# A change to a kernel

A Trainium2 kernel in Tile for eight cores. Each change is traced through the code before it is run; then its result is given, and at the end why.

## The inputs

From the reference program:

~~~python
D_MODEL = 1024
BATCH = 1
SEQ = 1024
DEPTH = 1
N_MIXERS = 3
RMS_EPS = 1e-6
BLOCK = 128
NEG = -1e30
SWA_HEAD_DIM = 64
SWA_HEADS = D_MODEL // SWA_HEAD_DIM
SWA_KV_HEADS = SWA_HEADS // 8
SWA_GROUP = SWA_HEADS // SWA_KV_HEADS
WINDOW = 128
SB_HEAD_DIM = 64
SB_HEADS = D_MODEL // SB_HEAD_DIM
RET_QK_DIM = 256
RET_HEADS = D_MODEL // RET_QK_DIM
RET_V_DIM = 2 * RET_QK_DIM
D_FF = 4 * D_MODEL
N_A = len(range(0, DEPTH, N_MIXERS))
N_B = len(range(1, DEPTH, N_MIXERS))
N_C = len(range(2, DEPTH, N_MIXERS))
kernel_name = "hybrid_swa_stickbreak_retnet_trunk"
_drawn_inputs = setup_float32
def setup_float32(seed: int = 0) -> dict:
    key = jax.random.key(0)
    ks = jax.random.split(key, 16)
    def dense(k, shape):
        return jax.random.normal(k, shape, jnp.float32) * (shape[-2] ** -0.5)
    def gain(k, shape):
        return 1.0 + 0.02 * jax.random.normal(k, shape, jnp.float32)
    swa_qkv_dim = (SWA_HEADS + 2 * SWA_KV_HEADS) * SWA_HEAD_DIM
    ret_in_dim = 2 * RET_HEADS * RET_QK_DIM + 2 * RET_HEADS * RET_V_DIM
    return {
        "x": jax.random.normal(ks[0], (BATCH, SEQ, D_MODEL), jnp.float32),
        "attn_norm": gain(ks[1], (DEPTH, D_MODEL)),
        "mlp_norm": gain(ks[2], (DEPTH, D_MODEL)),
        "final_norm": gain(ks[3], (D_MODEL,)),
        "swa_w_qkv": dense(ks[4], (N_A, D_MODEL, swa_qkv_dim)),
        "swa_sinks": 0.5 * jax.random.normal(ks[5], (N_A, SWA_HEADS), jnp.float32),
        "swa_w_o": dense(ks[6], (N_A, SWA_HEADS * SWA_HEAD_DIM, D_MODEL)),
        "sb_w_qkv": dense(ks[7], (N_B, D_MODEL, 3 * SB_HEADS * SB_HEAD_DIM)),
        "sb_w_o": dense(ks[8], (N_B, SB_HEADS * SB_HEAD_DIM, D_MODEL)),
        "ret_w_in": dense(ks[9], (N_C, D_MODEL, ret_in_dim)),
        "ret_w_o": dense(ks[10], (N_C, RET_HEADS * RET_V_DIM, D_MODEL)),
        "mlp_w_up": dense(ks[11], (DEPTH, D_MODEL, D_FF)),
        "mlp_w_down": dense(ks[12], (DEPTH, D_FF, D_MODEL)),
    }
def setup_float32(seed=0):
    import zlib
    import numpy as np
    out = dict(_drawn_inputs(seed))
    spreads = {}
    factors = {'attn_norm': 5.903, 'mlp_norm': 8.462, 'final_norm': 26.979, 'swa_sinks': 82.082}
    for name, (base, spread) in spreads.items():
        noise = np.random.default_rng([zlib.crc32(name.encode()), seed]).standard_normal(out[name].shape)
        drawn = base * np.exp(spread * noise) if base else spread * noise
        out[name] = __import__('jax').numpy.asarray(drawn.astype(out[name].dtype))
    for name, factor in factors.items():
        out[name] = (out[name] * factor).astype(out[name].dtype)
    return out
def setup_inputs():
    return {k: jnp.asarray(v).astype(jnp.bfloat16) for k, v in setup_float32(0).items()}
~~~

## The kernel

This version passes the check below. Lines that stand in the diff are not repeated here, as marked.

~~~python
import numpy as np
import concourse.bass as bass
import concourse.tile as tile
from concourse import mybir
from concourse.libnrt import PhysicalAddress, get_dma_mask_from_physical, logical_to_physical_core_id
from concourse.masks import make_identity
F32 = mybir.dt.float32
BF = mybir.dt.bfloat16
HF = mybir.dt.float16
ACT = mybir.ActivationFunctionType
ALU = mybir.AluOpType
ENG = mybir.EngineType
BIG = 1e30
EPS = 1e-6
def input_shard_spec():
    quad = ("core_b", "hbm")
    return {
        "x": (None, ("core_a", "core_b", "hbm"), None),
        "mlp_w_up": (None, None, quad),
        "mlp_w_down": (None, None, quad),
        "final_norm": (quad,),
    }
def _target(arm, rank):
    lg = arm.logical - arm.logical % 8 + rank
    phys = logical_to_physical_core_id(lg, arm.node_id_4, trn_type="TRN2")
    pa = PhysicalAddress.from_phys(phys)
    return pa.rid, pa.pnc, get_dma_mask_from_physical(arm.pa.phys, phys)
def _pick(mask, n, skip=0):
    e = [i for i in range(16) if mask >> i & 1][skip:skip + n]
    assert len(e) == n
    return sum(1 << i for i in e)
# ... lines 32 to 38 stand in the diff
    with (
        tc.tile_pool(name="w", bufs=1) as wp,
        tc.tile_pool(name="sb", bufs=1) as sb,
# ... lines 42 to 49 stand in the diff
        hrw = sb.tile([128, 4, 129], F32, name="hr")
        aS = sb.tile([128, 4, 2, 4, 128], BF, name="aS")
        aA = [sb.tile([128, 4, 2, 4, 128], BF, name=f"aA{t}") for t in range(4)]
        ysw = [sb.tile([128, 129], F32, name=f"ys{t}") for t in range(4)]
# ... lines 54 to 61 stand in the diff
            sems=13,
        ) as cc:
            s_kv, s_h, s_hr, s_a, s_y = cc.sems[0], cc.sems[1:4], cc.sems[4], cc.sems[5:9], cc.sems[9:13]
            def arms():
                for arm in tc.SwitchCoreId([ENG.Pool], n=256):
                    yield arm, arm.logical % 8
            def send(arm, src, dsts, mask):
                return bass.RemoteDMATransfer(
                    dma_engine_mask=mask,
                    srcs=[bass.Src(src)],
# ... lines 72 to 249 stand in the diff
                        for arm, r in arms():
# ... lines 251 to 279 stand in the diff
~~~

## The check

Each version is built for the chip and then run in the instruction-level simulator with its race detector on. The run must end, and the outputs must be finite and agree with the reference within bounds. A version can fail by a data race, a semaphore race, a deadlock, NaN or inf, wrong values, a read of memory that it has not written, or a refusal by the build. The simulator fills memory that was never written with NaN and refuses most reads of bytes that still belong to an earlier tile. Tile gives a tile its slot at its first write; tiles of one tag take their slots in the order in which the code first writes them, while other ready work may be reordered; a deadlock over slots is found when the kernel is built. The race detector takes semaphore waits and drains, with what follows from them, as order. Queue order serves between TensorE's matmuls and transposes, except in the row-tile case below; on another engine it does not order a compute instruction's write after an earlier compute instruction's read, whatever the distance. It also counts as data races, when nothing orders them, two engines on one PSUM bank and 32-partition quadrant, reads included; two matmuls from different row tiles of one tiling mode into one bank and quadrant; and two Pool instructions in which different Q7 cores both read or both write the same 16 partitions, the cores being counted from each operand's start partition. A wait on an engine's compute instruction covers its earlier compute instructions. Most reads of SBUF or PSUM bytes last written under another tensor's name are refused, padding included.

## Change 1, to the kernel above

~~~diff
--- before.py
+++ after.py
@@ -32,7 +32,6 @@
 def kernel(tc, ins, outs):
     nc = tc.nc
     x, out = ins["x"], outs[0]
-    pid_a = nc.scalar.partition_id()
     tbl = np.zeros((8, 128, 1), np.float32)
     tbl[0] = -BIG
     flag_d = nc.inline_tensor(tbl.reshape(8 * 128, 1), name="first_block_flag")
@@ -42,8 +41,28 @@
         tc.tile_pool(name="wk", bufs=2) as wk,
         tc.tile_pool(name="ps", bufs=2, space=bass.MemoryType.PSUM) as ps,
     ):
-        kvs = sb.tile([128, 2, 128], HF, name="kvs")
-        kvp = sb.tile([128, 2, 128], HF, name="kvp")
+        zz = sb.tile([128, 128], BF, name="zz")
+        nc.vector.memset(zz[:], 0.0)
+        xo = sb.tile([128, 1024], BF, name="xo")
+        nc.sync.dma_start(out=xo[:], in_=x[0])
+        wq_d = ins["swa_w_qkv"][0].rearrange("(k p) n -> p k n", p=128)
+        wkv = wp.tile([128, 8, 256], BF, name="wkv")
+        nc.sync.dma_start(out=wkv[:], in_=wq_d[:, :, 1024:1280])
+        wq = [wp.tile([128, 8, 256], BF, name=f"wq{j}") for j in range(4)]
+        for j in range(2):
+            nc.sync.dma_start(out=wq[j][:], in_=wq_d[:, :, 256 * j:256 * j + 256])
+        warm = sb.tile([128, 1], F32, name="warm")
+        nc.scalar.activation(out=warm[:], in_=zz[:, 0:1], func=ACT.Square)
+        gAM = sb.tile([16, 128], BF, name="gAM")
+        nc.scalar.dma_start(out=gAM[0:8, :], in_=ins["attn_norm"][0, :].rearrange("(k p) -> k p", p=128))
+        pid_a = nc.scalar.partition_id()
+        flag = sb.tile([128, 1], F32, name="flag")
+        nc.scalar.dma_start(out=flag[:], in_=flag_d[bass.ds(pid_a * 128, 128), :])
+        nc.scalar.dma_start(out=gAM[8:16, :], in_=ins["mlp_norm"][0, :].rearrange("(k p) -> k p", p=128))
+        snk = sb.tile([128, 16], BF, name="snk")
+        nc.scalar.dma_start(out=snk[:], in_=ins["swa_sinks"][0:1, :].to_broadcast([128, 16]))
+        kvs = sb.tile([128, 258], HF, name="kvs")
+        kvp = sb.tile([128, 258], HF, name="kvp")
         hTo = sb.tile([128, 8, 128], BF, name="hTo")
         hTr = [sb.tile([128, 8, 128], BF, name=f"hT{j}") for j in range(1, 4)]
         hxw = sb.tile([128, 4, 129], F32, name="hx")
@@ -54,8 +73,6 @@
         ybw = [sb.tile([128, 2, 4, 129], F32, name=f"yb{t}") for t in range(4)]
         hx, hr = hxw[:].bitcast(BF), hrw[:].bitcast(BF)
         ys, yb = [t[:].bitcast(BF) for t in ysw], [t[:].bitcast(BF) for t in ybw]
-        for t in ybw:
-            nc.vector.memset(t[:], 1.0)
         with tc.collective(
             replica_groups=[list(range(8))],
             shared_outs=[kvp[:], *[t[:] for t in hTr], hrw[:], *[t[:] for t in aA], *[t[:] for t in ybw]],
@@ -72,178 +89,240 @@
                     dsts=[bass.Dst(ap, rid=_target(arm, r)[0], pnc=_target(arm, r)[1], write_sem=s.sem) for r, ap, s in dsts],
                     alu_op=bass.HOSTGEN_ALU_COPY,
                 )
-            xo = sb.tile([128, 1024], BF, name="xo")
-            nc.sync.dma_start(out=xo[:], in_=x[0])
-            wqkv = wp.tile([128, 8, 1280], BF, name="wqkv")
-            wq_d = ins["swa_w_qkv"][0].rearrange("(k p) n -> p k n", p=128)
-            nc.sync.dma_start(out=wqkv[:, :, 1024:1280], in_=wq_d[:, :, 1024:1280])
-            for j in range(4):
-                nc.sync.dma_start(out=wqkv[:, :, 256 * j:256 * j + 256], in_=wq_d[:, :, 256 * j:256 * j + 256])
-            wo = wp.tile([128, 8, 1024], BF, name="wo")
-            wo_d = ins["swa_w_o"][0].rearrange("(k p) n -> p k n", p=128)
-            for j in range(2):
-                nc.sync.dma_start(out=wo[:, :, 512 * j:512 * j + 512], in_=wo_d[:, :, 512 * j:512 * j + 512])
-            wup = wp.tile([128, 8, 1024], BF, name="wup")
-            wup_d = ins["mlp_w_up"][0].rearrange("(k p) n -> p k n", p=128)
-            for j in range(2):
-                nc.sync.dma_start(out=wup[:, :, 512 * j:512 * j + 512], in_=wup_d[:, :, 512 * j:512 * j + 512])
-            wdn = wp.tile([128, 32, 256], BF, name="wdn")
-            wdn_d = ins["mlp_w_down"][0].rearrange("(k p) n -> p k n", p=128)
-            for j in range(4):
-                nc.sync.dma_start(out=wdn[:, 8 * j:8 * j + 8, :], in_=wdn_d[:, 8 * j:8 * j + 8, :])
-            gA = sb.tile([128, 8], BF, name="gA")
-            gM = sb.tile([128, 8], BF, name="gM")
-            nc.scalar.dma_start(out=gA[:], in_=ins["attn_norm"][0, :].rearrange("(k p) -> p k", p=128))
-            flag = sb.tile([128, 1], F32, name="flag")
-            nc.scalar.dma_start(out=flag[:], in_=flag_d[bass.ds(pid_a * 128, 128), :])
-            snk = sb.tile([128, 16], BF, name="snk")
-            nc.scalar.dma_start(out=snk[:], in_=ins["swa_sinks"][0:1, :].to_broadcast([128, 16]))
-            nc.scalar.dma_start(out=gM[:], in_=ins["mlp_norm"][0, :].rearrange("(k p) -> p k", p=128))
-            gF = sb.tile([128, 256], BF, name="gF")
-            nc.scalar.dma_start(out=gF[:], in_=ins["final_norm"][:].rearrange("(o d) -> o d", o=1).to_broadcast([128, 256]))
             ident = sb.tile([128, 128], BF, name="ident")
             make_identity(nc, ident[:])
-            idh = sb.tile([128, 128], HF, name="idh")
-            nc.vector.tensor_copy(out=idh[:], in_=ident[:])
             dist = sb.tile([128, 256], F32, name="dist")
             nc.gpsimd.iota(dist[:], pattern=[[-1, 256]], base=128, channel_multiplier=1, allow_small_or_imprecise_dtypes=True)
             nc.gpsimd.affine_select(out=dist[:], in_=dist[:], pattern=[[-1, 256]], base=128, channel_multiplier=1, compare_op=ALU.is_ge, fill=BIG * 1e4)
             nc.gpsimd.affine_select(out=dist[:], in_=dist[:], pattern=[[1, 256]], base=-1, channel_multiplier=-1, compare_op=ALU.is_ge, fill=BIG * 1e4)
             mh = sb.tile([128, 2], F32, name="mh")
-            nc.vector.memset(mh[:], -0.5)
-            def rstd(ss, n, name):
-                v = sb.tile([128, n], F32, name=name + "v")
-                nc.vector.tensor_scalar(out=v[:], in0=ss, scalar1=1.0 / 1024, scalar2=EPS, op0=ALU.mult, op1=ALU.add)
-                r = sb.tile([128, n], F32, name=name + "r")
-                nc.gpsimd.tensor_tensor(out=r[:], in0=v[:], in1=mh[:, 0:n], op=ALU.pow)
-                return r
-            gAf = sb.tile([128, 8], F32, name="gAf")
-            nc.vector.tensor_copy(out=gAf[:], in_=gA[:])
-            gMf = sb.tile([128, 8], F32, name="gMf")
-            nc.vector.tensor_copy(out=gMf[:], in_=gM[:])
-            xT = sb.tile([128, 8, 128], HF, name="xT")
-            junk = wk.tile([128, 1024], BF, name="junk", bufs=1)
-            ssx = sb.tile([128, 1], F32, name="ssx")
-            nc.scalar.activation(out=junk[:], in_=xo[:], func=ACT.Square, accum_out=ssx[:])
-            rx = rstd(ssx[:], 1, "x")
-            u = wk.tile([128, 1024], HF, name="u", bufs=1)
-            nc.vector.tensor_scalar(out=u[:], in0=xo[:], scalar1=rx[:, 0:1], scalar2=None, op0=ALU.mult)
-            pt = ps.tile([128, 8, 128], HF, name="tp")
-            for k in range(8):
-                nc.tensor.transpose(pt[:, k, :], u[:, 128 * k:128 * k + 128], idh[:])
-            nc.vector.tensor_tensor(out=xT[:], in0=pt[:], in1=gAf[:].rearrange("p (k o) -> p k o", o=1).to_broadcast([128, 8, 128]), op=ALU.mult)
-            pk = ps.tile([128, 2, 128], F32, name="mm")
-            for k in range(8):
-                nc.tensor.matmul(pk[:, 0, :], lhsT=wqkv[:, k, 1024:1152], rhs=xT[:, k, :], start=(k == 0), stop=(k == 7))
-            for k in range(8):
-                nc.tensor.matmul(pk[:, 1, :], lhsT=xT[:, k, :], rhs=wqkv[:, k, 1152:1280], start=(k == 0), stop=(k == 7))
-            nc.vector.tensor_copy(out=kvs[:], in_=pk[:])
-            for arm, r in arms():
-                nxt = (r + 1) % 8
-                cc.remote_dma_fused([send(arm, kvs[:], [(nxt, kvp[:], s_kv)], _pick(_target(arm, nxt)[2], 8))])
-            cc.wait_inc(s_kv, 8, acquire=[kvp[:]])
-            nb = sb.tile([128, 16, 256], F32, name="nb")
-            for h in range(16):
-                s = float(2.0 ** (-8.0 * (h + 1) / 16))
-                nc.vector.tensor_scalar(out=nb[:, h, 0:128], in0=dist[:, 0:128], scalar1=-s, scalar2=flag[:, 0:1], op0=ALU.mult, op1=ALU.add)
-                nc.vector.tensor_scalar(out=nb[:, h, 128:256], in0=dist[:, 128:256], scalar1=-s, scalar2=None, op0=ALU.mult)
-            nsnk = sb.tile([128, 16], F32, name="nsnk")
-            nc.vector.tensor_scalar(out=nsnk[:], in0=snk[:], scalar1=-1.0, scalar2=None, op0=ALU.mult)
+            nc.gpsimd.memset(mh[:], -0.5)
             kT = sb.tile([128, 2, 2, 256], HF, name="kT")
             nc.gpsimd.memset(kT[:], 0.0)
-            for b, src in ((1, kvs), (0, kvp)):
-                for kv in range(2):
-                    for par in range(2):
-                        nc.scalar.copy(out=kT[64 * par:64 * par + 64, kv, par, 128 * b:128 * b + 128], in_=src[64 * kv:64 * kv + 64, 0, :])
-            qT = sb.tile([128, 8, 128], HF, name="qT")
-            nmx = sb.tile([128, 16], F32, name="nmx")
-            lsum = sb.tile([128, 16], F32, name="lsum")
-            es = sb.tile([128, 16], F32, name="es")
-            rl = sb.tile([128, 16], F32, name="rl")
-            o = sb.tile([128, 16, 64], HF, name="o")
-            for g in range(4):
-                pq = ps.tile([128, 2, 128], F32, name="mm")
+            nc.vector.memset(kvs[:], 1.0)
+            def gate(dst, dep):
+                nc.vector.tensor_copy(out=dst, in_=dep)
+            with tc.manual_schedule(engines={ENG.PE, ENG.DVE, ENG.Activation}):
+                for i in range(36):
+                    pz = ps.tile([128, 4, 128], F32, name="mm")
+                    nc.tensor.matmul(pz[:, 0, :], lhsT=zz[:], rhs=zz[:], start=True, stop=True)
+                idh = sb.tile([128, 128], HF, name="idh")
+                nc.vector.tensor_copy(out=idh[:], in_=ident[:])
+                nb = sb.tile([128, 16, 256], F32, name="nb")
+                slope = [float(2.0 ** (-8.0 * (h + 1) / 16)) for h in range(16)]
+                def bias_own(h):
+                    nc.vector.tensor_scalar(out=nb[:, h, 128:256], in0=dist[:, 128:256], scalar1=-slope[h], scalar2=None, op0=ALU.mult)
+                def bias_prev(h):
+                    nc.vector.tensor_scalar(out=nb[:, h, 0:128], in0=dist[:, 0:128], scalar1=-slope[h], scalar2=flag[:, 0:1], op0=ALU.mult, op1=ALU.add)
+                for h in range(8):
+                    bias_own(h)
+                xT = sb.tile([128, 8, 128], HF, name="xT")
+                junk = wk.tile([128, 512], BF, name="junk", bufs=1)
+                junk2 = wk.tile([128, 512], BF, name="junk2", bufs=1)
+                ssx = sb.tile([128, 4], F32, name="ssx")
+                nc.scalar.activation(out=junk[:], in_=xo[:, 0:512], func=ACT.Square, scale=1.0 / 32, accum_out=ssx[:, 0:1])
+                nc.vector.tensor_tensor_reduce(out=junk2[:], in0=xo[:, 512:1024], in1=xo[:, 512:1024], scale=1.0 / 1024, scalar=0.0, op0=ALU.mult, op1=ALU.add, accum_out=ssx[:, 1:2])
+                nc.vector.tensor_scalar(out=ssx[:, 2:3], in0=ssx[:, 0:1], scalar1=ssx[:, 1:2], scalar2=EPS, op0=ALU.add, op1=ALU.add)
+                nc.gpsimd.tensor_tensor(out=ssx[:, 3:4], in0=ssx[:, 2:3], in1=mh[:, 0:1], op=ALU.pow)
+                pg = ps.tile([128, 16], BF, name="tp")
+                nc.tensor.transpose(pg[:], gAM[:], ident[0:16, 0:16])
+                gf = sb.tile([128, 16], F32, name="gf")
+                nc.vector.tensor_copy(out=gf[:], in_=pg[:])
+                nsnk = sb.tile([128, 16], F32, name="nsnk")
+                nc.vector.tensor_scalar(out=nsnk[:], in0=snk[:], scalar1=-1.0, scalar2=None, op0=ALU.mult)
+                u = wk.tile([128, 1024], HF, name="u", bufs=1)
+                for i in range(2):
+                    nc.vector.tensor_scalar(out=u[:, 512 * i:512 * i + 512], in0=xo[:, 512 * i:512 * i + 512], scalar1=ssx[:, 3:4], scalar2=None, op0=ALU.mult)
+                pt = [ps.tile([128, 4, 128], HF, name="tp") for _ in range(2)]
+                for k in range(8):
+                    nc.tensor.transpose(pt[k // 4][:, k % 4, :], u[:, 128 * k:128 * k + 128], idh[:])
+                def gcol(c0, n):
+                    return gf[:, c0:c0 + n].rearrange("p (k o) -> p k o", o=1).to_broadcast([128, n, 128])
+                nc.vector.tensor_tensor(out=xT[:, 0:4, :], in0=pt[0][:], in1=gcol(0, 4), op=ALU.mult)
+                for k in (4, 5, 6):
+                    nc.scalar.activation(out=xT[:, k, :], in_=pt[1][:, k - 4, :], func=ACT.Copy, scale=gf[:, k:k + 1])
+                nc.vector.tensor_tensor(out=xT[:, 7, :], in0=pt[1][:, 3, :], in1=gf[:, 7:8].to_broadcast([128, 128]), op=ALU.mult)
+                gate(wq[2][0:1, 0, 0:1], xT[0:1, 7, 0:1])
+                nc.sync.dma_start(out=wq[2][:], in_=wq_d[:, :, 512:768])
+                pk = ps.tile([128, 128], F32, name="mm")
+                pv = ps.tile([128, 128], F32, name="mm")
+                for k in range(8):
+                    nc.tensor.matmul(pk[:], lhsT=wkv[:, k, 0:128], rhs=xT[:, k, :], start=(k == 0), stop=(k == 7))
+                    nc.tensor.matmul(pv[:], lhsT=xT[:, k, :], rhs=wkv[:, k, 128:256], start=(k == 0), stop=(k == 7))
+                vs = kvs[:, 128:258].rearrange("p (a b) -> p a b", a=2)
+                vp = kvp[:, 128:258].rearrange("p (a b) -> p a b", a=2)
+                nc.vector.tensor_copy(out=kvs[:, 0:128], in_=pk[:])
+                nc.scalar.copy(out=vs[:, :, 0:64], in_=pv[:].rearrange("p (a b) -> p a b", a=2))
+                gate(wq[3][0:1, 0, 0:1], kvs[0:1, 0:1])
+                nc.sync.dma_start(out=wq[3][:], in_=wq_d[:, :, 768:1024])
+                for arm, r in arms():
+                    nxt = (r + 1) % 8
+                    cc.remote_dma_fused([send(arm, kvs[:], [(nxt, kvp[:], s_kv)], _pick(_target(arm, nxt)[2], 8))])
+                    if r:
+                        for t in ybw:
+                            nc.gpsimd.memset(t[:], 1.0)
+                cc.wait_inc(s_kv, 8, acquire=[kvp[:]])
+                wo = [wp.tile([128, 8, 512], BF, name=f"wo{j}") for j in range(2)]
+                wo_d = ins["swa_w_o"][0].rearrange("(k p) n -> p k n", p=128)
+                gate(wo[0][0:1, 0, 0:1], kvs[0:1, 1:2])
                 for j in range(2):
-                    c = 2 * g + j
-                    for k in range(8):
-                        nc.tensor.matmul(pq[:, j, :], lhsT=wqkv[:, k, 128 * c:128 * c + 128], rhs=xT[:, k, :], start=(k == 0), stop=(k == 7))
-                nc.scalar.mul(out=qT[:, 2 * g:2 * g + 2, :], in_=pq[:], mul=0.125)
-            for g in range(4):
-                kv = g // 2
-                P = wk.tile([128, 4, 256], HF, name="P")
+                    nc.sync.dma_start(out=wo[j][:], in_=wo_d[:, :, 512 * j:512 * j + 512])
+                wup = [wp.tile([128, 8, 512], BF, name=f"wup{j}") for j in range(2)]
+                wup_d = ins["mlp_w_up"][0].rearrange("(k p) n -> p k n", p=128)
                 for j in range(2):
+                    nc.sync.dma_start(out=wup[j][:], in_=wup_d[:, :, 512 * j:512 * j + 512])
+                def kcopies(b, src, eng):
+                    for kv in range(2):
+                        for par in range(2):
+                            eng(out=kT[64 * par:64 * par + 64, kv, par, 128 * b:128 * b + 128], in_=src[64 * kv:64 * kv + 64, 0:128])
+                kcopies(1, kvs, nc.vector.tensor_copy)
+                for h in range(8):
+                    bias_prev(h)
+                qT = sb.tile([128, 8, 128], HF, name="qT")
+                nmx = sb.tile([128, 16], F32, name="nmx")
+                es = sb.tile([128, 16], F32, name="es")
+                rl = sb.tile([128, 16], F32, name="rl")
+                o = sb.tile([128, 16, 64], HF, name="o")
+                oT = sb.tile([128, 8, 128], HF, name="oT")
+                pw = [ps.tile([128, 512], F32, name=f"pw{n}", bufs=1) for n in range(2)]
+                st = [{} for _ in range(4)]
+                def qproj(g):
+                    pq = ps.tile([128, 2, 128], F32, name="mm")
+                    for j in range(2):
+                        for k in range(8):
+                            nc.tensor.matmul(pq[:, j, :], lhsT=wq[g][:, k, 128 * j:128 * j + 128], rhs=xT[:, k, :], start=(k == 0), stop=(k == 7))
+                    nc.scalar.mul(out=qT[:, 2 * g:2 * g + 2, :], in_=pq[:], mul=0.125)
+                def score(g, j):
                     c = 2 * g + j
                     pS = ps.tile([128, 2, 256], F32, name="S")
-                    nc.tensor.matmul(pS[:].rearrange("p a b -> p (a b)"), lhsT=qT[:, c, :], rhs=kT[:, kv].rearrange("p a b -> p (a b)"), start=True, stop=True)
+                    nc.tensor.matmul(pS[:].rearrange("p a b -> p (a b)"), lhsT=qT[:, c, :], rhs=kT[:, g // 2].rearrange("p a b -> p (a b)"), start=True, stop=True)
+                    st[g]["S", j] = pS
+                def soft(g, j):
+                    if j == 0:
+                        st[g]["P"] = wk.tile([128, 4, 256], HF, name="P")
+                    P, pS = st[g]["P"], st[g]["S", j]
                     for par in range(2):
-                        h = 2 * c + par
+                        h = 4 * g + 2 * j + par
                         lg = wk.tile([128, 256], F32, name="lg")
                         nc.vector.tensor_tensor_reduce(out=lg[:], in0=nb[:, h, :], in1=pS[:, par, :], scale=-1.0, scalar=nsnk[:, h:h + 1], op0=ALU.add, op1=ALU.min, accum_out=nmx[:, h:h + 1])
-                        nc.scalar.activation(out=P[:, 2 * j + par, :], in_=lg[:], func=ACT.Exp, scale=-1.0, bias=nmx[:, h:h + 1], accum_out=lsum[:, h:h + 1])
-                hs = slice(4 * g, 4 * g + 4)
-                dsk = wk.tile([128, 4], F32, name="dsk")
-                nc.vector.tensor_tensor(out=dsk[:], in0=nmx[:, hs], in1=nsnk[:, hs], op=ALU.subtract)
-                nc.scalar.activation(out=es[:, hs], in_=dsk[:], func=ACT.Exp)
-                nc.vector.tensor_tensor(out=es[:, hs], in0=es[:, hs], in1=lsum[:, hs], op=ALU.add)
-                nc.vector.reciprocal(out=rl[:, hs], in_=es[:, hs])
-                pT = ps.tile([128, 4, 2, 128], HF, name="tp")
-                for i in range(4):
-                    for b in range(2):
-                        nc.tensor.transpose(pT[:, i, b, :], P[:, i, 128 * b:128 * b + 128], idh[:])
-                PT = wk.tile([128, 4, 2, 128], HF, name="PT")
-                if g % 2:
-                    nc.scalar.copy(out=PT[:], in_=pT[:])
-                else:
-                    nc.vector.tensor_copy(out=PT[:], in_=pT[:])
-                pO = ps.tile([128, 4, 64], F32, name="mm")
-                for i in range(4):
-                    for b, src in ((1, kvs), (0, kvp)):
-                        nc.tensor.matmul(pO[:, i, :], lhsT=PT[:, i, b, :], rhs=src[:, 1, 64 * kv:64 * kv + 64], start=(b == 1), stop=(b == 0))
-                nc.vector.tensor_tensor(out=o[:, hs, :], in0=pO[:], in1=rl[:, hs].rearrange("p (k o) -> p k o", o=1).to_broadcast([128, 4, 64]), op=ALU.mult)
-            of = o[:].rearrange("p h d -> p (h d)")
-            pt = ps.tile([128, 8, 128], HF, name="tp")
-            for k in range(8):
-                nc.tensor.transpose(pt[:, k, :], of[:, 128 * k:128 * k + 128], idh[:])
-            oT = sb.tile([128, 8, 128], HF, name="oT")
-            nc.vector.tensor_copy(out=oT[:], in_=pt[:])
-            ssh = sb.tile([128, 4], F32, name="ssh")
-            for n in range(2):
-                pw = ps.tile([128, 2, 256], F32, name="S")
+                        nc.scalar.activation(out=P[:, 2 * j + par, :], in_=lg[:], func=ACT.Exp, scale=-1.0, bias=nmx[:, h:h + 1])
+                def sink(g):
+                    hs = slice(4 * g, 4 * g + 4)
+                    dsk = wk.tile([128, 4], F32, name="dsk")
+                    nc.vector.tensor_tensor(out=dsk[:], in0=nmx[:, hs], in1=nsnk[:, hs], op=ALU.subtract)
+                    nc.scalar.activation(out=es[:, hs], in_=dsk[:], func=ACT.Exp)
+                def trans(g):
+                    pT = ps.tile([128, 4, 2, 128], HF, name="tp")
+                    for i in range(4):
+                        for b in range(2):
+                            nc.tensor.transpose(pT[:, i, b, :], st[g]["P"][:, i, 128 * b:128 * b + 128], idh[:])
+                    PT = wk.tile([128, 4, 2, 128], HF, name="PT")
+                    nc.vector.tensor_copy(out=PT[:, 0:2], in_=pT[:, 0:2])
+                    nc.scalar.copy(out=PT[:, 2:4], in_=pT[:, 2:4])
+                    st[g]["PT"] = PT
+                def pvmul(g):
+                    hs = slice(4 * g, 4 * g + 4)
+                    pO = ps.tile([128, 4, 65], F32, name="mm")
+                    for i in range(4):
+                        for b, src in ((1, vs), (0, vp)):
+                            nc.tensor.matmul(pO[:, i, :], lhsT=st[g]["PT"][:, i, b, :], rhs=src[:, g // 2, :], start=(b == 1), stop=(b == 0))
+                    nc.vector.tensor_tensor(out=es[:, hs].rearrange("p (k o) -> p k o", o=1), in0=pO[:, :, 64:65], in1=es[:, hs].rearrange("p (k o) -> p k o", o=1), op=ALU.add)
+                    nc.vector.reciprocal(out=rl[:, hs], in_=es[:, hs])
+                    nc.vector.tensor_tensor(out=o[:, hs, :], in0=pO[:, :, 0:64], in1=rl[:, hs].rearrange("p (k o) -> p k o", o=1).to_broadcast([128, 4, 64]), op=ALU.mult)
+                of = o[:].rearrange("p h d -> p (h d)")
+                def otrans(g):
+                    pt = ps.tile([128, 2, 128], HF, name="tp")
+                    for j in range(2):
+                        c = 2 * g + j
+                        nc.tensor.transpose(pt[:, j, :], of[:, 128 * c:128 * c + 128], idh[:])
+                    nc.scalar.copy(out=oT[:, 2 * g:2 * g + 2, :], in_=pt[:])
+                def oproj(g):
+                    for n in range(2):
+                        for k in (2 * g, 2 * g + 1):
+                            nc.tensor.matmul(pw[n][:], lhsT=oT[:, k, :], rhs=wo[n][:, k, :], start=False, stop=(k == 7))
+                qproj(0)
+                qproj(1)
+                kcopies(0, kvp, nc.vector.tensor_copy)
+                score(0, 0)
+                score(0, 1)
+                soft(0, 0)
+                score(1, 0)
+                soft(0, 1)
+                sink(0)
+                score(1, 1)
+                for h in range(8, 12):
+                    bias_own(h)
+                    bias_prev(h)
+                qproj(2)
+                soft(1, 0)
+                trans(0)
+                soft(1, 1)
+                sink(1)
+                for h in range(12, 16):
+                    bias_own(h)
+                    bias_prev(h)
+                score(2, 0)
+                pvmul(0)
+                qproj(3)
+                score(2, 1)
+                soft(2, 0)
+                trans(1)
+                for n in range(2):
+                    nc.tensor.matmul(pw[n][:], lhsT=ident[:], rhs=xo[:, 512 * n:512 * n + 512], start=True, stop=False)
+                otrans(0)
+                soft(2, 1)
+                sink(2)
+                score(3, 0)
+                pvmul(1)
+                score(3, 1)
+                soft(3, 0)
+                oproj(0)
+                trans(2)
+                otrans(1)
+                soft(3, 1)
+                sink(3)
+                pvmul(2)
+                oproj(1)
+                trans(3)
+                otrans(2)
+                pvmul(3)
+                oproj(2)
+                otrans(3)
+                oproj(3)
+                ssh = sb.tile([128, 4], F32, name="ssh")
+                nc.vector.tensor_copy(out=hx[:, 0:2, 0:256], in_=pw[0][:].rearrange("p (a b) -> p a b", a=2))
+                nc.scalar.copy(out=hx[:, 2:4, 0:256], in_=pw[1][:].rearrange("p (a b) -> p a b", a=2))
+                pt = [ps.tile([128, 4, 128], BF, name="tp") for _ in range(2)]
                 for k in range(8):
-                    nc.tensor.matmul(pw[:].rearrange("p a b -> p (a b)"), lhsT=oT[:, k, :], rhs=wo[:, k, 512 * n:512 * n + 512], start=(k == 0), stop=(k == 7))
-                nc.vector.tensor_tensor(out=hx[:, 2 * n:2 * n + 2, 0:256], in0=pw[:], in1=xo[:, 512 * n:512 * n + 512].rearrange("p (a b) -> p a b", a=2), op=ALU.add)
-            pt = ps.tile([128, 8, 128], BF, name="tp")
-            for k in range(8):
-                nc.tensor.transpose(pt[:, k, :], hx[:, k // 2, 128 * (k % 2):128 * (k % 2) + 128], ident[:])
-            nc.vector.tensor_tensor(out=hTo[:], in0=pt[:], in1=gMf[:].rearrange("p (k o) -> p k o", o=1).to_broadcast([128, 8, 128]), op=ALU.mult)
-            for arm, r in arms():
-                q0, me = r - r % 4, r % 4
-                dsts = []
-                for g in range(4):
-                    if g != me:
-                        j = [i for i in range(4) if i != g].index(me)
-                        dsts.append((q0 + g, hTr[j][:], s_h[j]))
-                cc.remote_dma_fused([send(arm, hTo[:], dsts, 0xFFFF)])
-            for j in range(3):
-                cc.wait_inc(s_h[j], 16, acquire=[hTr[j][:]])
-            junk = wk.tile([128, 4, 256], BF, name="junk", bufs=1)
-            nc.scalar.activation(out=junk[:], in_=hx[:, :, 0:256], func=ACT.Square, accum_out=ssh[:, 0:1])
-            nc.vector.tensor_scalar(out=ssh[:, 1:2], in0=ssh[:, 0:1], scalar1=1.0 / 1024, scalar2=EPS, op0=ALU.mult, op1=ALU.add)
-            nc.vector.reciprocal(out=ssh[:, 2:3], in_=ssh[:, 1:2])
-            for g in range(4):
-                nc.vector.tensor_copy(out=hxw[:, g, 128:129], in_=ssh[:, 2:3])
-            for arm, r in arms():
-                q0, me = r - r % 4, r % 4
-                cc.remote_dma_fused([send(arm, hxw[:, g, :], [(q0 + g, hrw[:, me, :], s_hr)], 0xF << (4 * g)) for g in range(4)])
-            cc.wait_inc(s_hr, 16, acquire=[hrw[:]])
-            with tc.manual_schedule(engines={ENG.PE}):
+                    nc.tensor.transpose(pt[k // 4][:, k % 4, :], hx[:, k // 2, 128 * (k % 2):128 * (k % 2) + 128], ident[:])
+                nc.vector.tensor_tensor(out=hTo[:, 0:4, :], in0=pt[0][:], in1=gcol(8, 4), op=ALU.mult)
+                for k in (4, 5):
+                    nc.scalar.activation(out=hTo[:, k, :], in_=pt[1][:, k - 4, :], func=ACT.Copy, scale=gf[:, 8 + k:9 + k])
+                nc.vector.tensor_tensor(out=hTo[:, 6:8, :], in0=pt[1][:, 2:4, :], in1=gcol(14, 2), op=ALU.mult)
+                for arm, r in arms():
+                    q0, me = r - r % 4, r % 4
+                    dsts = []
+                    for g in range(4):
+                        if g != me:
+                            j = [i for i in range(4) if i != g].index(me)
+                            dsts.append((q0 + g, hTr[j][:], s_h[j]))
+                    cc.remote_dma_fused([send(arm, hTo[:], dsts, 0xFFFF)])
+                for j in range(3):
+                    cc.wait_inc(s_h[j], 16, acquire=[hTr[j][:]])
+                wdn = [wp.tile([128, 8, 256], BF, name=f"wdn{j}") for j in range(4)]
+                wdn_d = ins["mlp_w_down"][0].rearrange("(k p) n -> p k n", p=128)
+                gate(wdn[0][0:1, 0, 0:1], hTo[0:1, 7, 0:1])
+                for j in range(4):
+                    nc.sync.dma_start(out=wdn[j][:], in_=wdn_d[:, 8 * j:8 * j + 8, :])
+                gF = sb.tile([128, 256], BF, name="gF")
+                nc.sync.dma_start(out=gF[:], in_=ins["final_norm"][:].rearrange("(o d) -> o d", o=1).to_broadcast([128, 256]))
                 for j in range(4):
                     src = hTo if j == 0 else hTr[j - 1]
                     for hf in range(2):
                         pu = ps.tile([128, 4, 128], F32, name="mm")
                         for f in range(4):
                             for k in range(8):
-                                nc.tensor.matmul(pu[:, f, :], lhsT=wup[:, k, 512 * hf + 128 * f:512 * hf + 128 * f + 128], rhs=src[:, k, :], start=(k == 0), stop=(k == 7))
+                                nc.tensor.matmul(pu[:, f, :], lhsT=wup[hf][:, k, 128 * f:128 * f + 128], rhs=src[:, k, :], start=(k == 0), stop=(k == 7))
                         a1 = wk.tile([128, 4, 128], BF, name="a1")
                         nc.scalar.activation(out=a1[:], in_=pu[:], func=ACT.Relu)
                         nc.vector.tensor_tensor(out=aS[:, j, hf], in0=a1[:], in1=a1[:], op=ALU.mult)
@@ -251,29 +330,43 @@
                             q0, me = r - r % 4, r % 4
                             t = me if j == 0 else [i for i in range(4) if i != me][j - 1]
                             cc.remote_dma_fused([send(arm, aS[:, j, hf], [(q0 + g, aA[t][:, me, hf], s_a[t]) for g in range(4)], 0xFFFF)])
-                for t in range(4):
+                    if j == 0:
+                        for i in range(2):
+                            junk = wk.tile([128, 512], BF, name="junk", bufs=1)
+                            nc.scalar.activation(out=junk[:], in_=hx[:, 2 * i:2 * i + 2, 0:256], func=ACT.Square, scale=1.0 / 32, accum_out=ssh[:, i:i + 1])
+                        nc.vector.tensor_scalar(out=ssh[:, 2:3], in0=ssh[:, 0:1], scalar1=ssh[:, 1:2], scalar2=EPS, op0=ALU.add, op1=ALU.add)
+                        nc.vector.reciprocal(out=ssh[:, 3:4], in_=ssh[:, 2:3])
+                        for g in range(4):
+                            nc.vector.tensor_copy(out=hxw[:, g, 128:129], in_=ssh[:, 3:4])
+                        for arm, r in arms():
+                            q0, me = r - r % 4, r % 4
+                            cc.remote_dma_fused([send(arm, hxw[:, g, :], [(q0 + g, hrw[:, me, :], s_hr)], 0xF << (4 * g)) for g in range(4)])
+                        cc.wait_inc(s_hr, 16, acquire=[hrw[:]])
+                def down(t):
                     cc.wait_inc(s_a[t], 128, acquire=[aA[t][:]])
-                for t in range(4):
                     pd = ps.tile([128, 256], F32, name="S")
                     for kk in range(32):
-                        nc.tensor.matmul(pd[:], lhsT=aA[t][:, kk // 8, kk // 4 % 2, kk % 4, :], rhs=wdn[:, kk, :], start=(kk == 0), stop=(kk == 31))
+                        nc.tensor.matmul(pd[:], lhsT=aA[t][:, kk // 8, kk // 4 % 2, kk % 4, :], rhs=wdn[kk // 8][:, kk % 8, :], start=(kk == 0), stop=(kk == 31))
                     y = wk.tile([128, 256], F32, name="y")
                     nc.vector.scalar_tensor_tensor(out=y[:], in0=pd[:], scalar=hrw[:, t, 128:129], in1=hr[:, t, 0:256], op0=ALU.mult, op1=ALU.add)
                     jk = wk.tile([128, 256], BF, name="jk")
-                    nc.scalar.activation(out=jk[:], in_=y[:], func=ACT.Square, accum_out=ysw[t][:, 128:129])
+                    nc.scalar.activation(out=jk[:], in_=y[:], func=ACT.Square, scale=1.0 / 32, accum_out=ysw[t][:, 128:129])
                     nc.vector.tensor_tensor(out=ys[t][:, 0:256], in0=y[:], in1=gF[:], op=ALU.mult)
                     for arm, r in arms():
                         m = _target(arm, 0)[2]
                         cc.remote_dma_fused([send(arm, ysw[t][:], [(0, ybw[t][:, r // 4, r % 4, :], s_y[t])], _pick(m, 8))])
                         if r == 0:
                             cc.wait_inc(s_y[t], 64, acquire=[ybw[t][:]])
-                    st = wk.tile([128, 2], F32, name="st")
-                    nc.vector.tensor_reduce(out=st[:], in_=ybw[t][:, :, :, 128:129].rearrange("p a b o -> p a (b o)"), axis=mybir.AxisListType.X, op=ALU.add)
-                    ry = rstd(st[:], 2, f"y{t}")
+                def final(t):
+                    sy = wk.tile([128, 4], F32, name="sy")
+                    nc.vector.tensor_reduce(out=sy[:, 0:2], in_=ybw[t][:, :, :, 128:129].rearrange("p a b o -> p a (b o)"), axis=mybir.AxisListType.X, op=ALU.add)
+                    nc.gpsimd.tensor_scalar(out=sy[:, 2:4], in0=sy[:, 0:2], scalar1=EPS, scalar2=-0.5, op0=ALU.add, op1=ALU.pow)
                     for g in range(2):
                         ob = wk.tile([128, 4, 256], BF, name="ob")
-                        if g:
-                            nc.scalar.mul(out=ob[:], in_=yb[t][:, g, :, 0:256], mul=ry[:, g:g + 1])
-                        else:
-                            nc.vector.tensor_scalar(out=ob[:], in0=yb[t][:, g, :, 0:256], scalar1=ry[:, g:g + 1], scalar2=None, op0=ALU.mult)
-                        nc.sync.dma_start(out=out[0, 512 * g + 128 * t:512 * g + 128 * t + 128, :], in_=ob[:].rearrange("p a b -> p (a b)"))
+                        nc.vector.tensor_scalar(out=ob[:], in0=yb[t][:, g, :, 0:256], scalar1=sy[:, 2 + g:3 + g], scalar2=None, op0=ALU.mult)
+                        (nc.sync, nc.scalar)[g].dma_start(out=out[0, 512 * g + 128 * t:512 * g + 128 * t + 128, :], in_=ob[:].rearrange("p a b -> p (a b)"))
+                for t in range(4):
+                    down(t)
+                    if t:
+                        final(t - 1)
+                final(3)
~~~

### Trace

1. Hunks in order.
   - Hunk 1 removes an early `pid_a`.
   - Hunk 2 adds `zz`, hoists `xo`, splits the QKV weights into `wkv` and `wq[j]`, packs both gains into `gAM` [16,128], and widens `kvs`/`kvp` to [128,258].
   - Hunk 3 drops the DVE memset of `ybw`.
   - Hunk 4 rewrites norm, KV, attention and output projection inside `tc.manual_schedule` for PE, DVE and Activation. PSUM tags are `mm`, `tp`, `S`, `pw0` and `pw1`. It adds a ones column in V, gated weight loads, and memsets of `ybw` in the `if r:` arms.
   - Hunk 5 moves the `ssh`/`hxw` exchange under `j == 0`, splits the tail into `down(t)` and `final(t)`, and puts output DMAs on two queues.

2. PSUM space. Do the tags fit? `mm`, `tp` and `S` have two slots each, and `pw0` and `pw1` one each, so 8 banks, all the chip has. The largest tiles, `pT` [128,4,2,128] HF and `pw` [128,512] F32 among them, are 2048 bytes. `pO` [128,4,65] F32 is 1040 bytes. It fits exactly.

3. SBUF space. Weights are 69,632 bytes, `nb` 16,384, `ybw` 16,512, `aS` and `aA` 40,960, and the `hT` set 8,192. The rest of `sb` is about 22 KiB and `wk` about 23 KiB. That is near 197,000 bytes against about 212,992. It fits with more than 5 KiB to spare.

4. Slots with three engines in fixed order. A cycle needs a first write whose slot is freed only by a later line.
   - `mm`: 36 `pz` tiles have no reader. Then come `pk`, `pv`, `pq0`, `pq1`, `pq2`, `pO0`, `pq3`, `pO1`, `pO2`, `pO3` and the `pu` tiles; each helper contains its own reader, each `pu` is read by the Relu after it, and `pk`/`pv` are copied before `qproj(0)`.
   - `tp`: `pg` is read into `gf` before `pt[1]` is written; later tiles are read where they are made.
   - `S`: `score(1,0)` follows `soft(0,0)`, `score(1,1)` follows `soft(0,1)`, `score(2,0)` follows `soft(1,1)`, and both `score(3,·)` follow `soft(2,1)`.
   - `P`: the third, at `soft(2,0)`, comes after `trans(0)`; the fourth, at `soft(3,0)`, after `trans(1)`.
   - `PT`: `trans(2)` comes after `pvmul(0)`, and `trans(3)` after `pvmul(1)`.

   Every release precedes its claimant, so no slot cycle forms.

5. Two engines on one bank. `nc.vector.tensor_copy(out=PT[:, 0:2], in_=pT[:, 0:2])` and `nc.scalar.copy(out=PT[:, 2:4], in_=pT[:, 2:4])` read one bank. The Trainium skill's PSUM page says even two reads collide there. Do they overlap? Tile orders any same-bank pair from two engines within a tensor, so the second waits. The same applies to `pt[1]`, read by Activation and DVE for both `xT` and `hTo`. `pk` and `pv` are separate tiles, hence separate banks, so their copies may run together.

6. Accumulation bits. `pw[n]` opens with `ident` times `xo`, `start=True`; `oproj(0..3)` then add with `start=False`, ending at k=7. Does anything clear that bank in between? `pw0`/`pw1` own their banks, and the intervening transposes and starts fall in other banks. In `pO`, group i finishes its b=0 matmul before group i+1 starts; the clear affects bits, not data. `pk` and `pv` interleave, but in different banks. The sums hold.

7. Ones column. `nc.vector.memset(kvs[:], 1.0)` runs first, then k fills 0:128 and v fills `vs[:, :, 0:64]`. Columns 64 of each [2,65] block stay 1.0. The send covers all 258 elements, so `kvp` arrives complete. The product's column 64 is the sum of P, added to `es`, which `sink(g)` made earlier. This replaces `lsum`. Core 0 receives core 7's block, but `flag` is -1e30 there and P is 0.

8. Norm arithmetic. Activation squares with scale 1/32, giving x²/1024. The DVE reduce uses scale 1/1024; its attention use, with scale -1 and `min` against a negated sink, already scales before reducing. Column 2 is the mean plus EPS, and Pool raises it to -0.5 into column 3. The tail's `sy` uses sums already divided by 1024. `ssh` is a reciprocal, matching the squared Relu. Values agree.

9. Gains. `pg[p, c] = gAM[c, p]`: columns 0-7 attention, 8-15 MLP. `gcol(0,4)`, scales 4-6 and column 7 cover `xT`; `gcol(8,4)`, scales 12-13 and `gcol(14,2)` cover `hTo`. The transpose has 16 output elements, an even unit-step run.

10. Biases before use. `bias_own` and `bias_prev` for heads 0-7 precede `soft(0,0)`. Heads 8-11 and 12-15 precede `soft(2,0)`, which first reads head 8. `kcopies(0, kvp, …)` precedes `score(0,0)`. Its partition shift has one SBUF input, so the skill's two-input DVE hang cannot arise.

11. `ybw`. Who writes it before `final`? On cores 1-7 the Pool memset in the `if r:` arm. On core 0 there is no memset; the remote writes fill all eight blocks and `cc.wait_inc(s_y[t], 64, acquire=[ybw[t][:]])` covers them: 8 senders times 8 engines. No local write can meet a remote one on core 0. Every `ys` word is written: bytes 0-511 by DVE, column 128 by Activation.

12. Cross-core waits. Pool sends both j=0 `aS` pieces and then `hxw`, and waits for 16. Every core sends its own before waiting, and the `s_h` waits precede. `s_a[t]` expects 4 senders × 2 halves × 16 = 128. All `aS` sends precede `down(0)`. Core 0 waits on `s_y[0]` inside `down(0)`, before its wait on `s_a[1]`; peers reach their `y[0]` send without anything further from core 0. No loop closes.

13. Gates. `gate(wq[2][0:1, 0, 0:1], …)` writes one element that the following DMA overwrites wholly. The write under the same name orders the DMA behind it. `wq[3]`, `wo[0]` and `wdn[0]` follow the same form, each before its PE readers.

14. Operand legality. The DVE operations with a PSUM input have only one. Pool reads only `ssx`, `mh` and `sy`, all SBUF. Pool's `tensor_scalar` with `pow` is a new form; the Trainium skill does not say more. `scale=gf[:, k:k+1]` is a per-partition pointer, which an activation takes.

15. Shapes. `junk` is [128,512] while `in_=hx[:, 2 * i:2 * i + 2, 0:256]` is [128,2,256]. Elements agree, 512 each, and the hardware walks separate patterns; the old line matched shapes exactly. Whether the builder demands equal ranks is not printed, so this stays a residual doubt rather than a finding.

16. Weighing. No definite fault emerged. The riskiest new access is the split read of `pT` by two engines, closed by Tile's ordering of same-bank pairs within one tensor. Next are the rank difference in `junk` and the Pool `pow`. The forecast is that the version passes, with a build refusal as the likeliest alternative.

Verdict before the run: it passes the check (chance of passing: 80 in 100).

### Result

The version was refused by the build.

~~~text
AssertionError: tensor_scalar on nc.gpsimd: op0=add and op1=pow must each be one of bypass, add, subtract, mult, max, min, is_equal, is_gt, is_ge, is_le, is_lt, the Pool engine's TENSOR_SCALAR op set (neuron-cc: NCC_IXCG966 "Instruction engine check failed (Pool)"; a bit-vector op pair is a Vector-engine-only form there, NCC_IBIR766). not_equal and the bit-vector ops run on nc.vector.tensor_scalar; divide, pow, mod and abs_max on neither engine's tensor_scalar
~~~

## Trying a fix

The message refuses a `tensor_scalar` on `nc.gpsimd` whose ops are `add` and `pow`; `pow` is outside the op set it lists, and it adds that neither engine's `tensor_scalar` takes `pow`. The one printed line with that pair is in `final(t)`: `nc.gpsimd.tensor_scalar(out=sy[:, 2:4], ..., op0=ALU.add, op1=ALU.pow)`, which change 1 put in place of `rstd(st[:], 2, ...)`. Moving it to the Vector engine would be refused too. A repair can add EPS with a legal op and take the power with `nc.gpsimd.tensor_tensor` against `mh`, the form that the passing kernel used and that the `ssx` line keeps. `mh` already holds two columns of -0.5. The sum needs columns of its own, so `sy` grows from four to six. No other printed `tensor_scalar` uses `pow`.

~~~diff
--- before.py
+++ after.py
@@ -359,7 +359,8 @@
                             cc.wait_inc(s_y[t], 64, acquire=[ybw[t][:]])
                 def final(t):
-                    sy = wk.tile([128, 4], F32, name="sy")
+                    sy = wk.tile([128, 6], F32, name="sy")
                     nc.vector.tensor_reduce(out=sy[:, 0:2], in_=ybw[t][:, :, :, 128:129].rearrange("p a b o -> p a (b o)"), axis=mybir.AxisListType.X, op=ALU.add)
-                    nc.gpsimd.tensor_scalar(out=sy[:, 2:4], in0=sy[:, 0:2], scalar1=EPS, scalar2=-0.5, op0=ALU.add, op1=ALU.pow)
+                    nc.vector.tensor_scalar(out=sy[:, 4:6], in0=sy[:, 0:2], scalar1=EPS, scalar2=None, op0=ALU.add)
+                    nc.gpsimd.tensor_tensor(out=sy[:, 2:4], in0=sy[:, 4:6], in1=mh[:, 0:2], op=ALU.pow)
                     for g in range(2):
                         ob = wk.tile([128, 4, 256], BF, name="ob")
~~~

The two lines compute (sum + EPS) to the power -0.5 into the same columns 2 and 3, each with a form already accepted in the base kernel. The DVE add follows its reduce, and the Pool result still precedes both scalings, so no order closes a cycle. Two more fp32 columns cost 8 bytes a slot before padding. The remaining risk is a fault that the refusal hid, in the slots, the races or the eight-core run; none is visible in the printed lines. Chance of passing: 77 in 100.

The patched version passed the check.

The run confirms that the refusal is gone and shows no second fault; the patched version was not run on a chip. The patch cures the fault but gives up the single fused Pool instruction. "The sum needs columns of its own" is false: `es` is already updated in place by a DVE `tensor_tensor`, so four columns would likely do. "Each with a form already accepted in the base kernel" holds for the Pool power only: no printed `tensor_scalar` of the base kernel has `add` as `op0`, or `add` alone. A Pool `tensor_scalar` with `add` alone was another place for EPS.

## Why change 1 failed

The deciding rule comes from the message: each op of a `tensor_scalar` on `nc.gpsimd` is checked against that instruction's own set, and one op outside it refuses the build. Before the change, `rstd` protected these lines by leaving only mult and add to `tensor_scalar` and giving the root to another instruction. The arithmetic was never at fault.

The trace in hindsight. Step 14 reached the line and went wrong: it called Pool's `tensor_scalar` with `pow` "a new form" and took the absence of a known rule as leave. Step 16 ranked it after the split read of `pT`, though it named a build refusal as the likeliest alternative. Step 8 checked the arithmetic of the power but not the instruction form. The printed code gave a warning: the removed `rstd` and the new `ssx` line both take the power with `nc.gpsimd.tensor_tensor` and the constant tensor `mh`, after a DVE `tensor_scalar` that adds EPS. It did not state the op set.

Step 15's doubt about `junk` ranks is answered for the build: the patched version keeps that line and passed.

Step 12 read each `cc.wait_inc` as a stop in Pool's order ("and waits for 16", "before its wait on `s_a[1]`"). By default the call only declares the count: it executes nothing and holds no engine, and this core's later reads and writes of the buffers in `acquire=` wait. Step 14's "Pool reads only `ssx`, `mh` and `sy`" leaves out `dist`, which both `affine_select` lines read; that is SBUF too. Neither slip bears on the refusal.

To carry over. When a change writes a Pool `tensor_scalar`, with one op or two, check each op against that instruction's op set; pow accepted in a Pool `tensor_tensor` does not carry over to `tensor_scalar`, on Pool or on the Vector engine.
